# A change to a kernel

A Trainium2 kernel in raw Bass. Each change is traced through the code before it is run; then its result is given, and at the end why.

## The inputs

From the reference program:

~~~python
D_MODEL = 1024
BATCH = 1
SEQ = 512
DEPTH = 1
D_MIX = D_MODEL
D_LRU = D_MIX // 2
LRU_HEADS = 8
LRU_HEAD_DIM = D_LRU // LRU_HEADS
CONV_WIDTH = 4
LRU_C = 8.0
D_FOURIER = D_MIX - D_LRU
FOURIER_GROUPS = 4
FOURIER_GROUP_DIM = D_FOURIER // FOURIER_GROUPS
D_IN_PROJ = 2 * D_LRU + D_FOURIER
N_EXPERTS = 16
CAPACITY_FACTOR = 2
D_FF_EXPERT = 2 * D_MODEL
EPS = 1e-6
CHUNK = 64
LEFT_CHUNKS = 8
BAND_CHUNKS = LEFT_CHUNKS + 1
BAND = BAND_CHUNKS * CHUNK
N_HEADS = 8
HEAD_DIM = 64
ATTN_WIDTH = N_HEADS * HEAD_DIM
MAX_REL = 128
N_REL = CHUNK + MAX_REL
ATTN_SCALE = 1.0 / math.sqrt(HEAD_DIM)
NEG_INF = -1e30
SSM_WIDTH = 512
SSM_GROUP = 16
SSM_GROUPS = SSM_WIDTH // SSM_GROUP
SSM_STATE = 64
DT_MIN = 0.001
DT_MAX = 0.1
NORM_EPS = 1e-6
IN_COLS = 4 * ATTN_WIDTH + 2 * SSM_WIDTH + 2 * D_MODEL
SPLITS = list(np.cumsum([ATTN_WIDTH, ATTN_WIDTH, ATTN_WIDTH, ATTN_WIDTH, SSM_WIDTH, SSM_WIDTH, D_MODEL])[:])
_drawn_inputs = setup_inputs
def setup_inputs(seed=0):
    out = dict(first_inputs(seed))
    for name, value in second_inputs(seed + 1).items():
        if name != "x":
            out[name + "_2"] = value
    return out
def setup_inputs(seed=0):
    import zlib
    import numpy as np
    out = dict(_drawn_inputs(seed))
    spreads = {}
    factors = {'norm1_g': 3.136,
     'conv_b': 2.914,
     'lru_ba_f': 8.0,
     'lru_bx_f': 8.0,
     'lru_ba_b': 8.0,
     'lru_bx_b': 8.0,
     'norm2_g': 3.665,
     'normf_g': 2.712,
     'norm_gain_2': 8.0,
     'rel_bias_2': 8.0,
     'ssm_a_re_2': 64.0,
     'ssm_a_im_2': 64.0,
     'ssm_log_dt_2': 64.0,
     'ssm_b_re_2': 64.0,
     'ssm_b_im_2': 64.0,
     'ssm_c_re_2': 64.0,
     'ssm_c_im_2': 64.0,
     'b_glu_2': 53.947,
     'gate_bias_2': 40.359,
     'final_gain_2': 7.792}
    for name, (base, spread) in spreads.items():
        noise = np.random.default_rng([zlib.crc32(name.encode()), seed]).standard_normal(out[name].shape)
        drawn = base * np.exp(spread * noise) if base else spread * noise
        out[name] = __import__('jax').numpy.asarray(drawn.astype(out[name].dtype))
    for name, factor in factors.items():
        out[name] = (out[name] * factor).astype(out[name].dtype)
    return out
~~~

## The kernel

This version passes the check below. Parts that the changes do not touch are left out, as marked.

~~~python
from contextlib import ExitStack
import numpy as np
import concourse.bass as bass
from concourse import mybir
f32, f32r = mybir.dt.float32, mybir.dt.float32r
ALU = mybir.AluOpType
ACT = mybir.ActivationFunctionType
AX = mybir.AxisListType.X
P = 128
S = 512
D = 1024
TT = S // P
KT = D // P
LRU = D // 2
CT = LRU // P
CONV = 4
CONV_LEFT = CONV // 2
NE = 16
CAP = 2 * S // NE
# ... lines 20 to 29 left out
GRP, SG, NS = 32, 16, 64
T8 = P // SG
NCH = S // T8
# ... lines 33 to 41 left out
UNIT = 2048
RING = 12
RING2 = 3
B1_UNITS = 12
WIDE = 2 * UNIT
E_UNITS = 12
WIDE_RING = RING // 2
EARLY = 3
# ... lines 50 to 54 left out
TINY = -float(np.finfo(np.float32).tiny)
# ... lines 56 to 60 left out
COLS = [("g1", KT), ("g2", KT), ("gb2", KT), ("conv_w", CONV * CT), ("conv_b", CT),
# ... lines 62 to 75 left out
        self.bank_full, self.unit_used = bank_full, unit_used
# ... lines 77 to 94 left out
def build(nc, x, cols_d, cst_d, wbd_d, w_in, dft_s, earlier_d, w_out, w_gate, w_up, w_down, gf_d, w_in2, relp,
          bc_d, w_glu, w_ao, w_so, w_out2, gfin_d, out, u_dram, y_dram, x_dram, l_dram):
    with ExitStack() as ctx:
        base = (nc.sbuf_base + 31) // 32 * 32
        ends = {}
        def area(name, off, *shape, parts=P, dtype=f32):
            n = int(np.prod(shape))
            assert off >= 0 and off + n <= SBUF, (name, off + n)
            ends[name] = off + -(-n // 8) * 8
            v = nc.alloc_sbuf_tensor_at(name, [P, n], dtype, offset=base + 4 * off)[0:parts, :]
            if len(shape) == 1:
                return v
            letters = "abcd"[:len(shape)]
            return v.rearrange(f"p ({' '.join(letters)}) -> p {' '.join(letters)}",
                               **dict(zip(letters[1:], shape[1:])))
        def area_r(name, off, *shape):
            return area(name, off, *shape, dtype=f32r)
        def flat(v):
            return v.rearrange("p a b -> p (a b)")
        ring = [area(f"ring{s}", s * UNIT, UNIT) for s in range(RING)]
        ring_r = [area_r(f"ring{s}_r", s * UNIT, UNIT) for s in range(RING)]
        wide = [area(f"wide{s}", s * WIDE, WIDE) for s in range(WIDE_RING)]
        xres = area("xres", RING * UNIT, TT, D)
        nrm = area("nrm", ends["xres"], TT, D)
        hT = area("hT", ends["nrm"], KT, S)
        hT_hi = area_r("hT_hi", ends["nrm"], KT, S)
        hT_lo = area_r("hT_lo", ends["xres"], KT, S)
        added, turned_rows = nrm, xres
        hT_lo2 = area_r("hT_lo2", RING * UNIT, KT, S)
        extra = area("extra", ends["xres"], WIDE)
        cols = area("cols", ends["hT"], NCOLS)
        cst = area("cst", ends["cols"], NCST)
        stat = area("stat", ends["cst"], 64)
        hbias = area("hbias", ends["stat"], 4 * CT + 3 * KT)
        kpos = area("kpos", ends["hbias"], 2 * CT)
        kneg = area("kneg", ends["kpos"], 2 * CT)
        eps = stat[:, 63:64]
        slot_row = area("slot_row", ends["kneg"], 1, dtype=mybir.dt.uint32)
        Z = ends["slot_row"]
        ident, dft, slotrow = cst[:, 0:P], cst[:, P:3 * P], cst[:, 3 * P:3 * P + CAP]
        group_of = cst[:, 3 * P + CAP:NCST]
        def col(name, i=0, n=1):
            return cols[:, COL[name] + i:COL[name] + i + n]
        mixT = area("mixT", Z, 2 * CT, S)
# ... lines 139 to 150 stand in the diff
        fold = area("fold", ends["hi_dft"], CT, HALF)
        sin_part = area("sin_part", ends["hi_dft"], CT, HB)
        swapped = area("swapped", max(ends["fold"], ends["sin_part"]), S)
        four_hi = area_r("four_hi", 0, 2, 2, CT, P)
        four_lo = area_r("four_lo", ends["four_hi"], 2, 2, CT, P)
        mid_hi = area_r("mid_hi", ends["four_lo"], CT, P)
        mid_lo = area_r("mid_lo", ends["mid_hi"], CT, P)
        aff = area("aff", Z, TT, NE + 2)
        posT = area("posT", ends["aff"], TT, NE + 2)
        sel = area("sel", ends["posT"], TT, CAP)
        gsel = area("gsel", ends["sel"], TT, 2, CAP)
        gselT = area("gselT", ends["gsel"], TT, P)
# ... lines 163 to 167 left out
        eo = area("eo", ends["actT"], 512)
# ... lines 169 to 173 left out
        slot_x2 = area("slot_x2", 11 * UNIT, 512)
        chosenT = area_r("chosenT", ends["gsel"], S)
        slot_hi, slot_lo = (area_r(n, ends["th"] + i * 512, 512) for i, n in enumerate(("slot_hi", "slot_lo")))
        lent = area("lent", ends["xinT"], WIDE)
# ... lines 178 to 189 stand in the diff
        zaT = area("zaT", 3 * UNIT, CT, S)
        zsT = area("zsT", 11 * UNIT, CT, S)
        gaT = area("gaT", 6 * UNIT, KT, S)
        assert ends["gaT"] <= RING * UNIT
        hi_b2 = [ring_r[s] for s in B2_HI]
        att_a = area("att_a", ends["xres"], 10 * P)
        att_b = area("att_b", ends["att_a"], 6 * P)
        att_c = area("att_c", 8 * UNIT, 4 * P)
# ... lines 198 to 216 left out
        hbd = area("hbd", ends["ybuf"], 2, CGP, 2, NCH)
        tmp = area("tmp", ends["hbd"], 2, 512)
        wext = area("wext", ends["tmp"], 2, CGP, P)
        wc = area("wc", ends["wext"], 2, CGP, (T8 + 1) * SG)
        st = area("st", ends["wc"], 2, CGP, P)
        toep = area("toep", ends["st"], CG, P)
        gsT = area("gsT", ends["tmp"], KT, S)
        gfb = area("gfb", ends[f"early{EARLY - 2}"], D)
        prep = area("prep", ends["wext"], 24, GP)
        prot = area("prot", ends["prep"], 2, GP, NCH // 2)
        assert ends["gsT"] <= ends["toep"] and ends["prot"] <= ends["toep"]
        za_hi = area_r("za_hi", ends["pT"], CT, S)
        y_hi = area_r("y_hi", ends["za_hi"], CT, S)
        ga_hi = area_r("ga_hi", ends["pT"], KT, S)
        ys_hi = area_r("ys_hi", ends["bbd"], CT, S)
        za_lo, y_lo, ys_lo, ga_lo = (area_r(f"{n}_lo", ends[n] - w * S, w, S)
                                     for n, w in (("zaT", CT), ("qT", CT), ("kT", CT), ("gaT", KT)))
        assert ends["ga_hi"] <= ends["bbd"]
# ... lines 235 to 250 left out
        unit_used = sem("unit_used")
# ... lines 252 to 258 left out
        cols_in, cst_in, gf_in, rel_in = sem("cols_in"), sem("cst_in"), sem("gf_in"), sem("rel_in")
        bc_in, gfin_in = sem("bc_in"), sem("gfin_in")
        dve_step, act_step, pool_step = sem("dve_step"), sem("act_step"), sem("pool_step")
        square_sum, root_mean, normed = sem("square_sum"), sem("root_mean"), sem("normed")
        folded = sem("folded")
        pad_zero, halves, lam_ln, k_ready = (
            sem("pad_zero"), sem("halves"), sem("lam_ln"), sem("k_ready"))
        swap_in, decay_ready, gate_squared = sem("swap_in"), sem("decay_ready"), sem("gate_squared")
        conv_ready, acts_ready, m2_ready, root_ready, lru_done = (
            sem("conv_ready"), sem("acts_ready"), sem("m2_ready"), sem("root_ready"), sem("lru_done"))
        gelu_in, gelu_tanh, gt_free = sem("gelu_in"), sem("gelu_tanh"), sem("gt_free")
        soft_in, soft_out, aff_ready, pos_ready = (
            sem("soft_in"), sem("soft_out"), sem("aff_ready"), sem("pos_ready"))
        earlier_in, sel_ready, gsel_ready, tanh_ready, act_ready = (
            sem("earlier_in"), sem("sel_ready"), sem("gsel_ready"), sem("tanh_ready"), sem("act_ready"))
# ... lines 274 to 391 left out
        def read(name, ins):
            ins.then_inc(bank_read[jobs.bank(name)], 1)
# ... lines 394 to 414 left out
        split_tiles = [f"{n}{k}" for n, w in (("xT", KT), ("four", 2), ("mix", CT), ("lru", CT), ("yT", KT), ("za", CT), ("y", CT),
                                              ("ys", CT), ("ga", KT)) for k in (Y_ORDER if n == "yT" else range(w))]
# ... lines 417 to 425 left out
        def high_stands(eng, tile):
            eng.wait_ge(hi_ready, split_tiles.index(tile) + 1)
        def both_stand(eng, tile):
            if tile in jobs.of:
                was_read(eng, tile)
            else:
                eng.wait_ge(lo_ready, in_sbuf.index(tile) + 1)
# ... lines 433 to 448 left out
        def _(sp):
            def load(unit, src, inner):
                s = slot_of(unit)
                if unit >= MOE_END:
# ... lines 453 to 455 left out
                    sp.wait_ge(unit_used, last + 1)
                    if v == SLOT8_BACK:
                        sp.wait_ge(*jobs.end(f"pv{PAIRS - 1}"))
                sp.dma_start(view(unit, inner), src).then_inc(ring_full[s], 16)
            for t in range(TT):
                sp.dma_start(xres[:, t, :], x[t * P:(t + 1) * P, :]).then_inc(x_in[t], 16)
            w_in_k = w_in.rearrange("(k p) n -> p k n", p=P)
            top_rows, rest_rows = slice(0, KT // 2), slice(KT // 2, KT)
            sp.dma_start(view(0, 256)[:, top_rows, :], w_in_k[:, top_rows, 0:256]).then_inc(ring_full[0], 16)
            sp.dma_start(view(0, 256)[:, rest_rows, :], w_in_k[:, rest_rows, 0:256]).then_inc(rest_in, 16)
# ... lines 466 to 470 left out
            sp.dma_start(ring[W_DFT][:, 0:NDFT], dft_s).then_inc(ring_full[W_DFT], 16)
            w_out_m = w_out.rearrange("(m p) n -> p m n", p=P)
            load(8, w_out_m[:, 4:6, :], D)
            sp.wait_ge(unit_used, 5)
            load(9, w_out_m[:, 6:8, :], D)
            load(10, w_out_m[:, 0:2, :], D)
            def load_halves(e, m, dst, arrived, i):
                if m < KT:
                    w, j = (w_gate, w_up)[m % 2], m // 2
                    src = w[bass.ds(e, 1), 2 * j * P:(2 * j + 2) * P, :].rearrange("a (p i) n -> p (a i n)", i=2)
                else:
                    j = m - KT
                    src = w_down[bass.ds(e, 1), 4 * j * P:(4 * j + 4) * P, :].rearrange("a (p i) n -> p (a i n)", i=4)
                sp.wait_ge(half_used[i], 1)
                sp.dma_start(dst[:, 0:UNIT], src[:, 0:UNIT]).then_inc(half_full[i], 16)
                sp.wait_ge(unit_used, B1_UNITS + i + 1)
                sp.dma_start(dst[:, UNIT:WIDE], src[:, UNIT:WIDE]).then_inc(arrived, 16)
            def load_expert(e, m, dst, arrived, parts=False):
                if m < KT:
                    w, j = (w_gate, w_up)[m % 2], m // 2
                    src = w[bass.ds(e, 1), 2 * j * P:(2 * j + 2) * P, :].rearrange("a (p i) n -> p (a i n)", i=2)
                else:
                    j = m - KT
                    src = w_down[bass.ds(e, 1), 4 * j * P:(4 * j + 4) * P, :].rearrange("a (p i) n -> p (a i n)", i=4)
                    if parts and j == 2:
                        sp.dma_start(dst[:, 0:2 * D], src[:, 0:2 * D]).then_inc(down_rows[2], 16)
                        dst, src = dst[:, 2 * D:], src[:, 2 * D:]
                    elif parts:
                        sp.dma_start(dst[:, 0:2 * D], src[:, 0:2 * D]).then_inc(down_rows[0], 16)
                        sp.dma_start(dst[:, 2 * D:3 * D], src[:, 2 * D:3 * D]).then_inc(down_rows[1], 16)
                        dst, src = dst[:, 3 * D:], src[:, 3 * D:]
                sp.dma_start(dst, src).then_inc(arrived, 16)
            def load_first(n):
                q = place(n)
                load_expert(0, n, moe_ring[q], moe_full[q])
            sp.wait_ge(unit_used, 7)
            load_first(0)
            sp.wait_ge(unit_used, 8)
# ... lines 509 to 515 stand in the diff
            load_first(3)
            load_first(4)
            sp.wait_ge(unit_used, 11)
            load_first(6)
# ... lines 520 to 530 stand in the diff
                    for m in range(E_UNITS):
                        n = (r + 1) * E_UNITS + m
                        q = place(n)
                        if first and q == MOE_RING + 1:
                            load_halves(r + 1, m, moe_ring[1], moe_full[1], 1)
                            continue
                        if first:
                            sp.wait_ge(unit_used, B1_UNITS + before_in_ring[q - MOE_RING] + 1)
                        else:
                            sp.wait_ge(unit_used, i * (TURN * E_UNITS) + (B1_UNITS + n - MOE_RING + 1))
# ... lines 541 to 548 left out
            for u, c in enumerate(order):
# ... lines 550 to 554 left out
                if u == RING2 - 1:
                    for t in range(TT):
                        sp.wait_ge(between, t + 1)
                        sp.dma_start(x_dram[t * P:(t + 1) * P, :], added[:, t, :]).then_inc(x_saved, 16)
            sp.wait_ge(x_saved, 16 * TT)
            sp.wait_ge(slot_x2_out, 16)
            sp.wait_ge(*jobs.end(f"pv{PAIRS - 1}"))
            sp.dma_start(added, x_dram.rearrange("(t p) n -> p t n", p=P)).then_inc(x_back, 16)
# ... lines 563 to 567 left out
            for o in range(2 * TT):
                t, h = o // 2, slice(o % 2 * 512, o % 2 * 512 + 512)
                sp.wait_ge(final_ready, o + 1)
                sp.dma_start(out[t * P:(t + 1) * P, h], added[:, t, h]).then_inc(stored, 16)
            sp.wait_ge(stored, 16 * 2 * TT)
        @block.tensor
        def _(pe):
# ... lines 575 to 780 left out
            def expert(e, turn, r, final=False):
# ... lines 782 to 844 left out
                for j in range(4):
                    parts, two = final and j == 3, final and j == 2
# ... lines 847 to 1039 left out
        def _(act_e):
            steps = [0]
            def link(ins):
                steps[0] += 1
# ... lines 1044 to 1049 stand in the diff
                for t in range(TT):
                    act_e.wait_ge(x_in[t], 16)
                    act_e.activation(nrm[:, t, :], xres[:, t, :], ACT.Square, scale=D ** -0.5,
# ... lines 1053 to 1060 stand in the diff
                    tile_hi(hT_hi[:, k, :], bank[k][:, :], scale=col(gain, k))
            def copy_out(name, dst, src=None):
                full(act_e, name)
                read(name, act_e.activation(dst, bank[jobs.bank(name)][:, :] if src is None else src, ACT.Copy))
            def weights_hi(unit):
                loaded(act_e, unit)
                if unit == 9:
                    act_e.wait_ge(unit_used, 6)
# ... lines 1069 to 1075 stand in the diff
                    s = B2_HI[unit - M]
                    act_e.wait_ge(unit_used, last_of[s // 2] + 1)
                elif unit > M:
                    act_e.wait_ge(unit_used, unit - 1)
                act_e.activation(hi_of(unit), used(unit, ring[slot_of(unit)]), ACT.Copy).then_inc(w_hi, 1)
# ... lines 1081 to 1089 stand in the diff
            link(act_e.activation(kneg, kneg, ACT.Exp, scale=-1.0))
            act_e.activation(kneg, kneg, ACT.Ln, bias=1.0).then_inc(lam_ln, 1)
            act_e.wait_ge(pad_zero, 1)
            def project_out(n):
                copy_out(f"in{n}", lrux[:, n, CONV_LEFT:CONV_LEFT + S] if n < CT else mixT[:, n if n < 8 else n - 8, :])
            def gates(c):
                if c == 0:
                    act_e.wait_ge(k_ready, 1)
                for d in range(2):
                    tile = gt[:, d, :, :]
                    if c:
                        act_e.wait_ge(gt_free, c)
                    for j in range(2):
                        name = f"lru{c}_{2 * d + j}"
                        full(act_e, name)
                        read(name, act_e.activation(tile[:, j, :], bank[jobs.bank(name)][:, :], ACT.Tanh, scale=0.5,
                                                    bias=hbias[:, (2 * d + j) * CT + c:(2 * d + j) * CT + c + 1]))
                    was_read(act_e, f"lru{c}_{2 * d}")
                    k = CT * d + c
                    act_e.activation(tile[:, 2, :], tile[:, 0, :], ACT.Exp, scale=kpos[:, k:k + 1],
                                     bias=kpos[:, k:k + 1])
                    act_e.activation(tile[:, 3, :], tile[:, 0, :], ACT.Tanh, scale=kneg[:, k:k + 1],
                                     bias=kneg[:, k:k + 1]).then_inc(decay_ready, 1)
                    act_e.wait_ge(decay_ready, 2 * c + d + 1)
                    act_e.activation(tile[:, 0, :], tile[:, 2, :], ACT.Square).then_inc(acts_ready, 1)
            def roots_of(c):
                for d in range(2):
                    act_e.wait_ge(m2_ready, 2 * c + d + 1)
                    act_e.activation(gt[:, d, 3, :], gt[:, d, 3, :], ACT.Sqrt).then_inc(root_ready, 1)
# ... lines 1119 to 1123 left out
            def gelu_tanhs(c):
                act_e.wait_ge(gelu_in, c + 1)
                act_e.activation(lrux[:, c, 0:S], lrux[:, c, 0:S], ACT.Tanh, scale=GELU_C * GELU_A).then_inc(gelu_tanh, 1)
            def gate_out(c):
# ... lines 1128 to 1130 left out
                act_e.activation(lrux[:, c, 0:S], mixT[:, c, :], ACT.Square).then_inc(gate_squared, 1)
# ... lines 1132 to 1174 left out
            for c in range(CT):
                act_e.wait_ge(lru_done, c + 1)
                tile_hi(mix_hi[c], mixT[:, c, :])
            weights_hi(11)
            for t in range(TT):
# ... lines 1180 to 1187 left out
                if t:
                    act_e.wait_ge(square_sum, TT + t)
                else:
                    act_e.wait_ge(lru_done, CT)
                act_e.activation(squares, xres[:, t, :], ACT.Square,
                                 accum_out=stat[:, 8 + t:9 + t]).then_inc(square_sum, 1)
                if t < TT - 1:
                    turned_out((0, 1))
            copy_out("logitT", logT, bank[jobs.bank("logitT")][:, 0:P])
            act_e.wait_ge(soft_in, 1)
            act_e.activation(aff[:, :, 0:NE], aff[:, :, 0:NE], ACT.Exp).then_inc(soft_out, 1)
            copy_out("scoreT", score, bank[jobs.bank("scoreT")][0:NE, :])
            act_e.wait_ge(bank_full[0], moe_told[0] - 1)
            act_e.activation(first_rows, bank[0][:, :], ACT.Copy).then_inc(bank_read[0], 1)
            full(act_e, "posT")
            read("posT", act_e.activation(posT[:, :, 0:NE], bank[jobs.bank("posT")][:, 0:TT * NE].rearrange("p (t e) -> p t e", t=TT),
                                          ACT.Copy))
            def expert(e, final=False):
# ... lines 1206 to 1220 left out
                act_e.wait_ge(unit_used, e * E_UNITS + (B1_UNITS + KT - 1))
                for b in range(2):
                    act_e.activation(th[:, b, :], bank[1 + b][:, :], ACT.Tanh, scale=0.5).then_inc(tanh_ready, 1)
# ... lines 1224 to 1232 left out
                if not final:
                    act_e.wait_ge(unit_used, e * E_UNITS + (B1_UNITS + E_UNITS))
                    act_e.activation(eo, bank[7][:, :], ACT.Copy).then_inc(bank_read[7], 1)
# ... lines 1236 to 1242 left out
            act_e.wait_ge(unit_used, last_of[B2_HI[0] // 2] + 1)
            act_e.activation(hi_of(M)[:, 0:UNIT // 2], ring[slot_of(M)][:, 0:UNIT // 2], ACT.Copy)
            act_e.wait_ge(slot_root, 1)
            act_e.activation(slot_hi, th[:, 0, :], ACT.Copy, scale=stat[:, 50:51]).then_inc(slot_high, 1)
            act_e.activation(hi_of(M)[:, UNIT // 2:UNIT], ring[slot_of(M)][:, UNIT // 2:UNIT], ACT.Copy).then_inc(w_hi, 1)
# ... lines 1248 to 1250 left out
            act_e.activation(prep[:, 0, :], col("log_dt", 0, GP), ACT.Exp).then_inc(prep_exp, 1)
            act_e.wait_ge(prep_in, 2)
            act_e.activation(prep[:, 3, :], prep[:, 1, :], ACT.Exp).then_inc(prep_exp, 1)
            act_e.activation(prep[:, 4, :], prep[:, 1, :], ACT.Exp, scale=float(T8)).then_inc(prep_exp, 1)
            act_e.wait_ge(sin_arg, 1)
            act_e.activation(prep[:, 7, :], prep[:, 5, :], ACT.Sin, scale=0.5).then_inc(prep_sin, 1)
# ... lines 1257 to 1277 left out
            for i in range(STEPS):
# ... lines 1279 to 1290 left out
                for n in range(2):
                    name, g = f"gate{2 * i + n}", 2 * i + n
                    full(act_e, name)
                    src = bank[jobs.bank(name)][:, :]
                    if g < 2 * CT:
                        dst = (zaT if g < CT else zsT)[:, g % CT, :]
                        if g == CT:
                            act_e.wait_ge(slot_x2_out, 16)
                        act_e.activation(dst, src, ACT.Tanh, scale=0.5).then_inc(th_ready, 1)
                    else:
                        j = g - 2 * CT
                        dst = (gaT if j < KT else gsT)[:, j % KT, :]
                        if j == KT:
                            full(act_e, f"ssm{CT - 1}")
                        read(name, act_e.activation(dst, src, ACT.Tanh, scale=0.5, bias=hbias[:, 24 + j:25 + j]))
                if i % 2 == 1 and i < HEADS:
                    for b in range(3):
                        w, at = (4, 3, 3)[b] * P, (0, 4, 7)[b] * P
                        for h in (i - 1, i):
                            name = f"probT{h}_{b}"
                            copy_out(name, pTs[h % 2][:, at:at + w], bank[jobs.bank(name)][:, 0:w])
                if i % 2 == 0 and 0 < i < HEADS:
# ... lines 1313 to 1323 left out
                if i in (GELU_STEP, GELU_STEP + 1):
                    cs = range(2 * (i - GELU_STEP), 2 * (i - GELU_STEP) + 2)
                    for c in cs:
                        act_e.wait_ge(ygelu_in, c + 1)
                        act_e.activation(tmp[:, c % 2, :], tmp[:, c % 2, :], ACT.Tanh, scale=GELU_C).then_inc(ytanh, 1)
# ... lines 1329 to 1332 left out
            weights_hi(M + 22)
            for n in range(CT):
                name = f"glu{n}"
                if n == 0:
                    full(act_e, f"score{PAIRS - 1}_1")
                full(act_e, name)
                read(name, act_e.activation(ysT[:, n, :], bank[jobs.bank(name)][:, :], ACT.Tanh, scale=0.25,
                                            bias=hbias[:, 16 + CT + n:17 + CT + n]))
            weights_hi(M + 23)
            for c in range(CT):
                act_e.wait_ge(glu_ready, c + 1)
                tile_hi(ys_hi[:, c, :], ysT[:, c, :])
            for u in range(24, 27):
                weights_hi(M + u)
            for d in range(KT):
# ... lines 1348 to 1352 left out
            for o in range(2 * TT):
                was_read(act_e, f"fin{o}")
                h = slice(o % 2 * 512, o % 2 * 512 + 512)
                act_e.activation(turned_rows[:, o // 2, h], added[:, o // 2, h], ACT.Square, scale=D ** -0.5,
                                 accum_out=stat[:, 40 + o:41 + o]).then_inc(square_sum, 1)
                if o % 2:
                    t = o // 2
                    act_e.wait_ge(half_sum, t + 1)
                    act_e.wait_ge(square_sum, 2 * TT + o + 1)
                    act_e.activation(stat[:, 52 + t:53 + t], stat[:, 40 + o:41 + o], ACT.Sqrt,
                                     bias=stat[:, 48 + t:49 + t]).then_inc(deviation, 1)
        @block.gpsimd
        def _(pool):
            steps = [0]
            def link(ins):
                steps[0] += 1
                ins.then_inc(pool_step, 1)
                pool.wait_ge(pool_step, steps[0])
            def roots(n0, count0):
                for t in range(TT):
                    pool.wait_ge(square_sum, count0 + t + 1)
# ... lines 1374 to 1377 left out
            pool.memset(lrux, 0.0).then_inc(pad_zero, 1)
            link(pool.memset(stat[:, 62:63], -0.5))
            def swap(c):
                pool.wait_ge(conv_ready, c + 1)
                if c:
                    full(pool, f"lru{c - 1}_3")
                for a in range(2):
                    pool.dma_start(swapped[64 - 64 * a:128 - 64 * a, :], conv[64 * a:64 * a + 64, c, :]).then_inc(swap_in, 16)
            for c in range(CT):
                swap(c)
            pool.wait_ge(lru_done, CT)
            pool.dma_start(earlier, earlier_d).then_inc(earlier_in, 16)
            roots(8, TT)
            pool.wait_ge(unit_used, B1_UNITS + WIDE_RING + EARLY)
            pool.dma_start(gfb, gf_d.partition_broadcast(P)).then_inc(gf_in, 16)
            for t in range(TT):
                c, g = stat[:, 28 + t:29 + t], stat[:, 36 + t:37 + t]
                pool.wait_ge(x_sums, t + 1)
                link(pool.tensor_scalar(c, stat[:, 24 + t:25 + t], 1.0, EPS, ALU.mult, ALU.add))
# ... lines 1397 to 1415 left out
            pool.indirect_dma_start(x_dram.rearrange("t (a c) -> (t a) c", a=2),
                                    bass.IndirectOffsetOnAxis(ap=slot_row, axis=0), slot_x2, None).then_inc(slot_x2_out, 16)
# ... lines 1418 to 1474 left out
            for t in range(TT):
                c = stat[:, 48 + t:49 + t]
                pool.wait_ge(square_sum, 2 * TT + 2 * t + 1)
                pool.tensor_scalar(c, stat[:, 40 + 2 * t:41 + 2 * t], 1.0, EPS, ALU.mult, ALU.add).then_inc(half_sum, 1)
        @block.vector
        def _(dve):
            steps = [0]
            def link(ins):
                steps[0] += 1
                ins.then_inc(dve_step, 1)
                dve.wait_ge(dve_step, steps[0])
            def tt(out_, a, b, op):
                return dve.tensor_tensor(out_, a, b, op)
# ... lines 1488 to 1498 left out
            def tile_lo(tile, dst, src, hi):
                high_stands(dve, tile)
                tt(dst, src, hi, ALU.subtract).then_inc(lo_ready, 1)
            def scaled_lo(prefix, gain, ks, low):
                for k in ks:
                    if prefix == "xT" and k >= 3 * KT // 4:
                        full(dve, f"{prefix}{KT - 1}")
                    high_stands(dve, f"{prefix}{k}")
# ... lines 1507 to 1519 stand in the diff
            dve.wait_ge(rest_high, 1)
            weights_lo(0)
            scaled_lo("xT", "g1", range(2, KT), hT_lo)
            weights_lo(1)
            dve.tensor_scalar(hbias[:, 0:4 * CT], col("bias_lru", 0, 4 * CT), 0.5, None, ALU.mult)
            dve.tensor_scalar(hbias[:, 4 * CT:4 * CT + 3 * KT], col("b_glu", 0, 3 * KT), 0.5, None, ALU.mult)
            wr = col("w_router", 0, KT * 2 * NE).rearrange("p (k e) -> p k e", k=KT)
            tt(wr, wr, col("g2", 0, KT).unsqueeze(2).to_broadcast([P, KT, 2 * NE]), ALU.mult)
            dve.wait_ge(lam_ln, 1)
            link(dve.tensor_scalar(kpos, col("lam", 0, 2 * CT), 0.0, None, ALU.min))
            link(tt(kpos, kpos, kneg, ALU.subtract))
            link(dve.tensor_scalar(kpos, kpos, LRU_C / 2, None, ALU.mult))
            dve.tensor_scalar(kneg, kpos, -1.0, None, ALU.mult).then_inc(k_ready, 1)
            def convolved(c):
                was_read(dve, f"in{c}")
                o = conv[:, c, :]
                link(dve.tensor_scalar(o, lrux[:, c, 0:S], col("conv_w", c), col("conv_b", c), ALU.mult, ALU.add))
# ... lines 1537 to 1541 left out
            def recurrence_inputs(c):
                for d in range(2):
                    dve.wait_ge(acts_ready, 2 * c + d + 1)
                    stt(gt[:, d, 3, :], gt[:, d, 0, :], 1.0, gt[:, d, 3, :], ALU.add, ALU.mult).then_inc(m2_ready, 1)
# ... lines 1546 to 1548 left out
            def recurrence_scans(c):
# ... lines 1550 to 1556 left out
                tt(conv[:, c, :], gt[:, 0, 0, :], gt[:, 1, 0, :], ALU.add).then_inc(gt_free, 1)
# ... lines 1558 to 1573 left out
            def gated_lru(c):
                dve.wait_ge(gelu_tanh, c + 1)
                link(stt(mixT[:, c, :], lrux[:, c, 0:S], 1.0, mixT[:, c, :], ALU.add, ALU.mult))
                stt(mixT[:, c, :], mixT[:, c, :], 0.5, conv[:, c, :], ALU.mult, ALU.mult).then_inc(lru_done, 1)
            def gelu_cubes():
                for c in range(CT):
                    dve.wait_ge(gate_squared, c + 1)
                    g = lrux[:, c, 0:S]
                    stt(g, g, 1.0 / GELU_A, mixT[:, c, :], ALU.add, ALU.mult).then_inc(gelu_in, 1)
# ... lines 1583 to 1668 left out
            def gated(e):
                return tt(gsel, sel.unsqueeze(2).to_broadcast([P, TT, 2, CAP]),
                          aff[:, :, bass.ds(e, 1)].unsqueeze(3).to_broadcast([P, TT, 2, CAP]), ALU.mult)
# ... lines 1672 to 1680 left out
            dve.wait_ge(earlier_in, 16)
            full(dve, "row0")
            for t in range(TT):
                last = dve.scalar_tensor_tensor(counted, bank[jobs.bank("row0")][:, :], aff[:, t, 0:1],
                                                earlier[:, (TT - 1 - t) * P:(TT - 1 - t) * P + S], ALU.subtract, ALU.is_gt,
                                                accum_out=stat[:, 24 + t:25 + t])
                if t < TT - 1:
                    link(last)
            read("row0", last)
            was_read(dve, "row0")
# ... lines 1691 to 1697 stand in the diff
            gathered()
            top_scores(range(2, CAP // 8))
# ... lines 1700 to 1705 stand in the diff
            def slot_products(e, factor=0.5):
                for b in range(2):
                    dve.wait_ge(tanh_ready, 2 * e + (b + 1))
                    stt(th[:, b, :], th[:, b, :], 1.0, bank[1 + b][:, :], ALU.add, ALU.mult).then_inc(bank_read[1 + b], 1)
                dve.wait_ge(unit_used, e * E_UNITS + (B1_UNITS + KT))
# ... lines 1711 to 1713 left out
            def expert(e, plain=False, first=False):
# ... lines 1715 to 1718 left out
                dve.wait_ge(sel_ready, e + 2)
                if plain:
                    dve.tensor_copy(gsel, sel.unsqueeze(2).to_broadcast([P, TT, 2, CAP])).then_inc(gsel_ready, 1)
                else:
                    gated(e + 1).then_inc(gsel_ready, 1)
                filled(0, 0)
                if not plain:
                    dve.wait_ge(gsel_ready, e + 2)
                    select(e + 2).then_inc(sel_ready, 1)
# ... lines 1728 to 1746 left out
            for t in range(TT):
                for b in SCATTER[2 * t:2 * t + 2]:
                    dve.wait_ge(bank_read[b], LAST * EU[b] + moe_uses[b])
                tt(turned_rows[:, t, :], added[:, t, :], gfb, ALU.mult).then_inc(gained, 1)
# ... lines 1751 to 1755 left out
            for t in range(TT):
                dve.wait_ge(x_root, t + 1)
                stt(added[:, t, :], added[:, t, :], stat[:, 28 + t:29 + t], gfb, ALU.mult, ALU.mult).then_inc(between, 1)
# ... lines 1759 to 1943 left out
            def scores_out(p, a):
                h = 2 * p + a
                for q in range(TT):
                    b, at = SCORE_AT[a, q]
                    name, nk, dst = f"score{p}_{b}", (q + 1) * P, att_tile(a, q)
                    full(dve, name)
                    src = bank[jobs.bank(name)][:, at:at + nk]
# ... lines 1951 to 1965 left out
            for i in range(STEPS):
# ... lines 1967 to 1983 left out
                for n in range(2):
                    g = 2 * i + n
                    if g < 2 * CT:
                        name = f"gate{g}"
                        dst = (zaT if g < CT else zsT)[:, g % CT, :]
# ... lines 1989 to 2021 left out
                read(name, dve.tensor_scalar(tmp[:, 0, :], bank[jobs.bank(name)][:, :], 0.5, col("b_glu", c),
                                             ALU.mult, ALU.add))
# ... lines 2024 to 2070 left out
def lay_out(i):
# ... lines 2072 to 2082 left out
    parts = {
        "g1": tiles(f["norm1_g"]), "g2": tiles(f["norm2_g"]), "gb2": tiles(f["norm_gain_2"][0]),
        "conv_w": tiles(f["conv_w"].reshape(-1)), "conv_b": tiles(f["conv_b"]),
        "bias_lru": np.concatenate([tiles(f[n]) for n in ("lru_ba_f", "lru_bx_f", "lru_ba_b", "lru_bx_b")], 1),
        "lam": np.concatenate([tiles(f["lru_lam_f"]), tiles(f["lru_lam_b"])], 1),
        "b_glu": tiles(f["b_glu_2"][0]), "gate_b": tiles(f["gate_bias_2"][0]),
# ... lines 2089 to 2096 left out
    cols = np.concatenate([parts[n] for n, _ in COLS], 1).astype(np.float32)
# ... lines 2098 to 2112 left out
    earlier = np.where(np.arange(S + (TT - 1) * P) <= (TT - 1) * P + np.arange(P)[:, None], TINY, 0.0).astype(np.float32)
# ... lines 2114 to 2121 left out
def kernel(**inputs):
# ... lines 2123 to 2126 left out
    for name, a in lay_out(inputs).items():
        a = np.ascontiguousarray(a)
        arrays[f"in_{name}"] = a
        args.append(nc.dram_tensor(f"in_{name}", a.shape, mybir.dt.from_np(a.dtype), kind="ExternalInput").ap())
    args.append(nc.dram_tensor("out", (S, D), f32, kind="ExternalOutput").ap())
    args.append(nc.dram_tensor("u_scratch", (LRU, T8, NCH), f32, kind="Internal").ap())
    args.append(nc.dram_tensor("y_scratch", (LRU, T8, NCH), f32, kind="Internal").ap())
    args.append(nc.dram_tensor("x_scratch", (S, D), f32, kind="Internal").ap())
    args.append(nc.dram_tensor("l_scratch", (CT, P, (2 * T8 - 1) * SG), f32, kind="Internal").ap())
# ... lines 2136 to 2138 left out
~~~

## The check

Each version is built for the chip and then run in the instruction-level simulator with its race detector on. The run must end, and the outputs must be finite and agree with the reference within bounds. A version can fail by a data race, a semaphore race, a deadlock, NaN or inf, wrong values, a read of memory that it has not written, or a refusal by the build. The simulator fills memory that was never written with NaN and refuses most reads of bytes that still belong to an earlier tile. The race detector takes semaphore waits and drains, with what follows from them, as order. Queue order serves between TensorE's matmuls and transposes, except in the row-tile case below; on another engine it does not order a compute instruction's write after an earlier compute instruction's read, whatever the distance. It also counts as data races, when nothing orders them, two engines on one PSUM bank and 32-partition quadrant, reads included; two matmuls from different row tiles of one tiling mode into one bank and quadrant; and two Pool instructions in which different Q7 cores both read or both write the same 16 partitions, the cores being counted from each operand's start partition. A wait on an engine's compute instruction covers its earlier compute instructions. Most reads of SBUF or PSUM bytes last written under another tensor's name are refused, padding included.

## Change 1, to the kernel above

~~~diff
--- before.py
+++ after.py
@@ -139,12 +139,11 @@
         lrux = area("lrux", ends["mixT"], CT, S + CONV)
         conv = area("conv", ends["lrux"], CT, S)
         gt = area("gt", ends["conv"], 2, 4, S)
-        ring.append(area("ring12", ends["conv"], UNIT))
-        ring_r.append(area_r("ring12_r", ends["conv"], UNIT))
-        hi_b1 = [ring_r[9], ring_r[5], ring_r[11], area_r("hi_out", ends["conv"] + UNIT, UNIT)]
+        last_slot = ends["conv"] - 48
+        ring.append(area("ring12", last_slot, UNIT))
+        ring_r.append(area_r("ring12_r", last_slot, UNIT))
+        hi_b1 = [ring_r[9], ring_r[5], ring_r[11], area_r("hi_out", ends["nrm"] + CT * S, UNIT)]
         squares = area("squares", ends["lrux"], D)
-        earlier = area("earlier", ends["squares"], S + (TT - 1) * P)
-        assert ends["earlier"] <= ends["conv"]
         mix_hi = [hT_hi[:, g, :] for g in range(CT)] + [area_r(f"mix_hi{g}", 3 * UNIT + g * S, S) for g in range(CT)]
         mix_lo = area_r("mix_lo", Z, 2 * CT, S)
         hi_dft = area_r("hi_dft", ends["gt"], NDFT)
@@ -178,12 +177,14 @@
         assert ends["lent"] == ends["eo"]
         first_rows = area("first_rows", ends["gsel"], 512)
         early = [area(f"early{EARLY - 1}", ends["nrm"], WIDE)]
-        late = [area(f"early{i}", ends["eo"] + i * WIDE, WIDE) for i in range(EARLY - 1)]
+        late = [area("early0", ends["eo"], WIDE), area("early1", ends["ring12"], WIDE)]
+        assert ends["early0"] <= ends["ring12"]
         early += late[::-1]
-        score = area("score", ends[f"early{EARLY - 2}"], S, parts=NE)
-        rank = area("rank", ends["score"], S, parts=NE)
-        top = area("top", ends["rank"], 8, parts=NE)
-        xT = [area("xT_a", ends["mixT"], KT // 2, S), area("xT_b", ends["gt"], KT // 2, S)]
+        earlier = area("earlier", ends["early1"], S + (TT - 1) * P)
+        top = area("top", ends["earlier"], 8, parts=NE)
+        score = area("score", ends["sel"], S, parts=NE)
+        rank = area("rank", ends["gsel"], S, parts=NE)
+        xT = [area("xT_a", ends["mixT"], KT // 2, S), area("xT_b", last_slot, KT // 2, S)]
         qT = area("qT", 0 * UNIT, CT, S)
         kT = area("kT", 1 * UNIT, CT, S)
         v_s = area("v_s", 2 * UNIT, TT, LRU)
@@ -509,7 +510,10 @@
             load_first(1)
             load_expert(0, EXTRA, extra, extra_full)
             sp.wait_ge(gt_free, CT)
+            high_stands(sp, f"lru{CT - 1}")
+            both_stand(sp, f"lru{CT - 1}")
             load(11, w_out_m[:, 2:4, :], D)
+            load_first(8)
             sp.wait_ge(unit_used, 9)
             load_first(2)
             sp.wait_ge(unit_used, 10)
@@ -520,11 +524,9 @@
             sp.wait_ge(unit_used, B1_UNITS)
             load_first(7)
             sp.wait_ge(*jobs.end("logitT"))
-            load_first(8)
+            load_first(9)
             sp.wait_ge(*jobs.end("logits"))
             load_expert(0, LENT, lent, lent_full)
-            sp.wait_ge(sel_ready, 1)
-            load_first(9)
             load_halves(0, E_UNITS - 1, moe_ring[0], moe_full[0], 0)
             def load_turn(i, first=False, final=False):
                 for r in range(TURN):
@@ -1044,6 +1046,7 @@
                 ins.then_inc(act_step, 1)
                 act_e.wait_ge(act_step, steps[0])
             act_e.dma_start(cst, cst_d).then_inc(cst_in, 16)
+            act_e.dma_start(cols, cols_d).then_inc(cols_in, 16)
             def deviations():
                 act_e.wait_ge(eps_set, 1)
                 act_e.activation(stat[:, 61:62], eps, ACT.Sqrt)
@@ -1053,8 +1056,6 @@
                                      accum_out=stat[:, t:t + 1]).then_inc(square_sum, 1)
                     act_e.wait_ge(square_sum, t + 1)
                     act_e.activation(stat[:, 4 + t:5 + t], stat[:, t:t + 1], ACT.Sqrt, bias=eps).then_inc(deviation, 1)
-                    if t == 0:
-                        act_e.dma_start(cols, cols_d).then_inc(cols_in, 16)
             def scaled_hi(prefix, gain, order=range(KT)):
                 for k in order:
                     full(act_e, f"{prefix}{k}")
@@ -1069,7 +1070,7 @@
                 elif unit == 10:
                     act_e.wait_ge(unit_used, 8)
                 elif unit == 11:
-                    act_e.wait_ge(gt_free, CT)
+                    act_e.wait_ge(unit_used, 8)
                 elif unit in in_units[2:]:
                     act_e.wait_ge(unit_used, in_units[in_units.index(unit) - 2] + 1)
                 elif unit in (M, M + 1):
@@ -1081,9 +1082,9 @@
             def tile_hi(dst, src, **kw):
                 act_e.activation(dst, src, ACT.Copy, **kw).then_inc(hi_ready, 1)
             deviations()
-            act_e.wait_ge(cols_in, 16)
             loaded(act_e, 0)
             act_e.activation(hi_of(0)[:, 0:UNIT // 2], ring[0][:, 0:UNIT // 2], ACT.Copy).then_inc(w_hi, 1)
+            act_e.wait_ge(cols_in, 16)
             scaled_hi("xT", "g1")
             weights_hi(1)
             act_e.wait_ge(halves, 1)
@@ -1507,13 +1508,12 @@
                     read(f"{prefix}{k}", stt(low[:, k, :], bank[k][:, :], col(gain, k), hT_hi[:, k, :], ALU.mult,
                                              ALU.subtract))
             for t in range(TT):
-                if t == TT - 1:
-                    dve.wait_ge(cols_in, 16)
-                    link(dve.tensor_scalar(kneg, col("lam", 0, 2 * CT), -1.0, None, ALU.mult))
-                    tt(kneg, kneg, col("lam", 0, 2 * CT), ALU.max).then_inc(halves, 1)
                 dve.wait_ge(deviation, t + 1)
                 link(dve.reciprocal(stat[:, 4 + t:5 + t], stat[:, 4 + t:5 + t]))
                 dve.tensor_scalar(nrm[:, t, :], xres[:, t, :], stat[:, 4 + t:5 + t], None, ALU.mult).then_inc(normed, 1)
+            dve.wait_ge(cols_in, 16)
+            link(dve.tensor_scalar(kneg, col("lam", 0, 2 * CT), -1.0, None, ALU.mult))
+            tt(kneg, kneg, col("lam", 0, 2 * CT), ALU.max).then_inc(halves, 1)
             scaled_lo("xT", "g1", range(2), hT_lo)
             dve.wait_ge(rest_in, 16)
             dve.tensor_copy(hi_of(0)[:, UNIT // 2:UNIT], ring[0][:, UNIT // 2:UNIT]).then_inc(rest_high, 1)
@@ -1691,7 +1691,6 @@
             tt(sel, stat[:, 24:28].unsqueeze(2).to_broadcast([P, TT, CAP]),
                slotrow.unsqueeze(1).to_broadcast([P, TT, CAP]), ALU.is_equal).then_inc(sel_ready, 1)
             dve.wait_ge(sel_ready, 1)
-            gated(0).then_inc(gsel_ready, 1)
             was_read(dve, "scoreT")
             top_scores(range(2))
             dve.wait_ge(bank_full[0], moe_told[0])
@@ -1700,6 +1699,8 @@
             link(dve.tensor_scalar(score, score, -0.5, None, ALU.is_lt))
             link(dve.tensor_tensor_scan(rank, ones[0:NE, :].to_broadcast([NE, S]), score, 0.0, ALU.mult, ALU.add))
             tt(rank, rank, score, ALU.mult).then_inc(pos_ready, 1)
+            dve.wait_ge(pos_ready, 1)
+            gated(0).then_inc(gsel_ready, 1)
             was_read(dve, "posT")
             dve.wait_ge(gsel_ready, 1)
             select(1).then_inc(sel_ready, 1)
~~~

### Trace

1. Hunks in order.
- Layout A: `ring12` moves from `ends["conv"]` to `last_slot = ends["conv"] - 48`; `hi_out` moves to `ends["nrm"] + CT * S`; `earlier` leaves the conv area.
- Layout B: `early1` moves to `ends["ring12"]`; `earlier` and `top` follow it; `score` goes to `ends["sel"]`, `rank` to `ends["gsel"]`, `xT_b` to `last_slot`.
- SP A: two waits on `lru3` before `load(11)`, and `load_first(8)` moved up behind it.
- SP B: `load_first(9)` takes the place of 8 after `logitT`; the wait `sel_ready, 1` goes.
- ACT: the `cols` DMA is issued at the start; `weights_hi(11)` waits `unit_used, 8` instead of `gt_free, CT`; the `cols_in` wait comes after the first half copy of unit 0.
- DVE: the `kneg` pair moves behind the norm loop; `gated(0)` moves behind the `rank` product with a new `pos_ready` wait.

2. Addresses in words from Z. `mixT` is 0..4096, `lrux` (4*516) 4096..6160, `conv` 6160..8208, `gt` 8208..12304, with `hi_dft` from 12304. `squares` is 6160..7184. New `ring12` is 8160..10208 and new `early1` is 10208..14304. `earlier` is 14304..15200 and `top` ends at 15208. `gfb` sits at 14304..15328. The `SBUF` constant is left out, so the total cannot be formed. The move of `early1` is small, and `swapped` stands behind `hi_dft` and `fold` in the same region.

3. Can unit 11 destroy live `conv` data? The wait on `gt_free, CT` suggests that unit 11 lands in `ring12`, though `slot_of` is left out. The first 48 words of `ring12` are `conv[:, 3, 464:512]`. The fourth `gt_free` comes from `tt(conv[:, c, :], ...)`. After it, `gated_lru(3)` still reads `conv[:, 3, :]` and increments `lru_done`. So `gt_free` alone would not protect those 48 words.

4. What does `high_stands(sp, "lru3")` wait for? `split_tiles` lists xT (8), four (4, by halves), mid (1), mix (4), lru (4), so `lru3` has index 20 and the wait is `hi_ready >= 21`. The ACT loop `act_e.wait_ge(lru_done, c + 1)` then `tile_hi(mix_hi[c], mixT[:, c, :])` supplies the four lru increments, the last needing `lru_done >= 4`. That count comes on completion of the last stt in `gated_lru(3)`, which is the `conv` reader. The chain DVE read, `lru_done`, ACT, `hi_ready`, SP DMA orders the overwrite, and step 3 closes on it.

5. Do the new SP waits make a cycle? ACT issues the lru `tile_hi` loop before `weights_hi(11)`, so it does not need unit 11 first. Units 8, 9 and 10 are already queued by SP. `both_stand` needs the low part of `lru3` from DVE. No printed DVE line puts a wait on unit 11 ahead of it, but the deciding lines (1583 to 1668) are left out. The later SP loads are expert weights, used after the output projection.

6. `load_first(8)`: what is live in 10208..14304? It holds part of `gt[:, 0]`, `gt[:, 1]`, `hi_dft`, and possibly parts of `fold` and `swapped`. The `gt` readers are closed by `gt_free, 4`. The count of 21 stands behind the mix tiles, which are the Fourier outputs, so the matmuls that read the DFT tables and `fold` have finished. `swapped` feeds the lru gate matmuls, which precede the scans. `place` is left out. If 8 is `early1`, its old wait on `logitT` matches the old overlap with `xT_b`. Now `xT_b` ends at 10208, exactly where `early1` starts.

7. `load_first(9)`: `early0` starts at the end of `eo` and must end by 10208 through the new assert. It can cover `xT_a`, `xT_b`, `squares` and `ring12`. The readers of xT are the router matmuls, closed by `jobs.end("logitT")`. The dropped `sel_ready` wait guarded `earlier`, which now lies outside.

8. `earlier` at 14304 is loaded by Pool after `lru_done, CT`. The gate matmuls that read `swapped` are done by then. Any remaining overlap with `fold` depends on `NDFT` and `HALF`, and those lines are left out. `gfb` overwrites `earlier` only after `unit_used >= B1_UNITS + WIDE_RING + EARLY`. That count lies behind `sel_ready`, and so behind the row0 comparisons that read it.

9. `hi_out` now covers `hT_hi[:, 4:8]`. Its last previous readers are the in-projection matmuls. `weights_hi(11)` waits `unit_used, 8`, past the input units, and sits behind the lru loop on ACT. `mix_hi[0..3]` use only k 0 to 3, so there is no overlap. The next writer is SP's `load_first(7)` into `early2`, which starts at `ends["nrm"]`, after `unit_used >= B1_UNITS`. That count needs all four row tiles, including t = 3, so every matmul reading `hi_out` is over.

10. `score` is 512 words at `ends["sel"]`, the same bytes as `gsel`. ACT writes it, `top_scores` uses it, then `tt(rank, rank, score, ALU.mult).then_inc(pos_ready, 1)` reads it last. Is the write by `gated(0)` ordered after that read on DVE? Queue order would not do, but `dve.wait_ge(pos_ready, 1)` stands between them. Its completion covers the earlier accesses as well.

11. `rank` shares bytes with `first_rows` and `gselT`. TensorE's first transposes into bank 0 read `first_rows`, on lines left out. The scan writing `rank` follows `dve.wait_ge(bank_full[0], moe_told[0])`, a count that those transposes raise. ACT's write of `first_rows` precedes that read. A later `gselT` write follows transposes of `gsel`, and `gsel` now exists only after `pos_ready`. TensorE reading `rank` for posT comes ahead of those transposes if its queue has that order.

12. Can the late `gated(0)` deadlock TensorE? DVE needs `scoreT`, bank 0 full and `pos_ready` before it, but not posT. A cycle would need TensorE to wait `gsel_ready, 1` ahead of the scoreT or bank 0 work. The lines are left out. `select(1)` still waits `gsel_ready, 1`, so its write of `sel` stays behind the read by `gated(0)`.

13. `cols` and `kneg`: the `cols` DMA still adds one 16. ACT waits before `col("g1")` is used, and DVE waits before `lam`. `halves` is incremented after all four `normed`, none of which needs ACT's later wait on `halves`. The Trainium skill (DMA: Bandwidth & Descriptors) says that only the full increment of 16 means all data landed, and both waits ask for 16.

14. Weighing. No printed line yields a certain fault. The riskiest new access is the DMA into `ring12` over `conv[:, 3, 464:512]`; `high_stands(sp, f"lru{CT - 1}")` closes it through `lru_done`. Doubt remains on the TensorE order around `gsel_ready` and on `earlier` against the Fourier scratch. The forecast is that the version will pass.

Verdict before the run: it passes the check (chance of passing: 77 in 100).

### Result

The version failed with a data race.

~~~text
RaceCondition: Single-core race (core 0)
WRITE(xT_b_143) without proper synchronization with prior op READ(ring12_r_98) which is PE instruction #609, but this WRITE is only synchronized with PE instructions through #608.
Prior Instruction I-1411 :  PE Matmult out=[dt.float32@bank5_set:[[512, 128], [1, 512]]] in=[dt.float32r@ring12_r_98_set:[[2048, 128], [1, 512]], dt.float32r@hT_hi_82_set+1280:[[4096, 128], [1, 128]]] start_tensor_calc=False stop_tensor_calc=False tile_size=(128, 128) tile_position=(0, 0) 
Current Instruction I-5245 : ACT Activation wait:S[bank_full2]>=7 out=[dt.float32@xT_b_143_set:[[2048, 128], [512, 4], [1, 128]]] in=[dt.float32@bank2_set:[[512, 128], [1, 512]], 0, 1, 0] func=ActivationFunctionType.Copy  update:S[bank_read2]++1
~~~

## Trying a fix

The message pairs ACT's write at the start of `xT_b`, ordered only through PE #608, with PE #609, which reads `ring12_r`. The offset 1280 in `hT_hi` is 2 * 512 + 256: mix tile 2, rows of t = 2. The write fills columns 0:128 of four rows, so it is t = 0. Unit 11 thus still serves later row tiles while the first is turned. The line that puts `xT_b` on `last_slot` set it off. A delayed copy would likely stall PE over its banks; a place is needed. At `ends["xT_a"]`, `xT_b` is 6144..8192 and `ring12` starts at 8160: only row 3's columns 480:512 are shared, written at t = 3 after the last unit 11 matmul. `squares` must then leave 6160..7184. It goes to 14304..15328, and the `earlier` DMA there must follow all four squares, which `roots(8, TT)` waits for.

~~~diff
--- before.py
+++ after.py
@@ -144,5 +144,5 @@
         ring_r.append(area_r("ring12_r", last_slot, UNIT))
         hi_b1 = [ring_r[9], ring_r[5], ring_r[11], area_r("hi_out", ends["nrm"] + CT * S, UNIT)]
-        squares = area("squares", ends["lrux"], D)
+        squares = area("squares", last_slot + UNIT + WIDE, D)
         mix_hi = [hT_hi[:, g, :] for g in range(CT)] + [area_r(f"mix_hi{g}", 3 * UNIT + g * S, S) for g in range(CT)]
         mix_lo = area_r("mix_lo", Z, 2 * CT, S)
@@ -185,5 +185,5 @@
         score = area("score", ends["sel"], S, parts=NE)
         rank = area("rank", ends["gsel"], S, parts=NE)
-        xT = [area("xT_a", ends["mixT"], KT // 2, S), area("xT_b", last_slot, KT // 2, S)]
+        xT = [area("xT_a", ends["mixT"], KT // 2, S), area("xT_b", ends["xT_a"], KT // 2, S)]
         qT = area("qT", 0 * UNIT, CT, S)
         kT = area("kT", 1 * UNIT, CT, S)
@@ -1388,6 +1388,6 @@
                 swap(c)
             pool.wait_ge(lru_done, CT)
+            roots(8, TT)
             pool.dma_start(earlier, earlier_d).then_inc(earlier_in, 16)
-            roots(8, TT)
             pool.wait_ge(unit_used, B1_UNITS + WIDE_RING + EARLY)
             pool.dma_start(gfb, gf_d.partition_broadcast(P)).then_inc(gf_in, 16)
~~~

Row tiles 0 to 2 of `xT_b` end at word 8064, below `ring12` at 8160, and tile 3 follows every matmul on unit 11. `squares` takes the same span as `gfb`, so the space total does not grow, and its first write has the same `lru_done` wait that `earlier` had. The `earlier` DMA now follows square_sum 8. Left-out uses of `squares`, the Fourier scratch and a second fault hidden so far are the risks; a pass is more likely than not. Chance of passing: 72 in 100.

The patched version passed the check.

The pass confirms that taking `xT_b` off `last_slot` cures the race (the patched version was not run on a chip). `ring12` and `xT_b` still share 32 words. That those are written after the last unit 11 matmul was a guess at left-out PE lines, which the run bears out. The patch gives up the overlap of the `earlier` load with the squares. No run tested the `squares` and Pool hunks alone.

## Why change 1 failed

The rule is in the message: a write must be ordered after another engine's earlier reads of the same bytes. Before change 1 this pair needed no wait, because `ring12` lay at 8208 to 10256 and `xT_b` began at 12304. The Trainium skill's architecture page calls engines independent and unsynchronized access a real hazard, so a chip may multiply by overwritten weights (not run).

The trace in hindsight. Step 7 stops short: "The readers of xT are the router matmuls, closed by `jobs.end("logitT")`." Nothing in the message contradicts that sentence, though its "hence" does not carry, since the yT banks fill only after `logitT`; but it protects only what waits for a full yT bank or for `logitT`, such as `load_first(9)`. The step names `xT_b` and `ring12` side by side and never asks about the one's write against the other's read. The message shows the write of `xT_b` ordered only through PE #608, so it does not wait for `logitT`. It is likely made by `turned_out((0, 1))`, which stands inside the loop over t; the body of that function is left out.

The first slip is in step 2, which lists the new places but leaves out `xT_b`, although step 1 names its move to `last_slot`. Step 6 then computes "`xT_b` ends at 10208, exactly where `early1` starts" without comparing it with `ring12`, given in step 2 as 8160..10208. Two printed lines with the same offset, `area("ring12", last_slot, UNIT)` and `area("xT_b", last_slot, KT // 2, S)`, showed the alias. Step 14 therefore ranked the wrong overlap as riskiest. The chain in step 4 for `conv` holds on the printed lines, and the patched version, which keeps it, passed.

To carry over. When a layout change makes two buffers overlap, compare each pair of overlapping ranges and ask whether every write to shared bytes is ordered after the last earlier read of those bytes. In a loop over tiles, check the first tile whose write touches shared bytes against the last tile that reads them; in SBUF, writes outside the overlap need no such order, as tiles 0 to 2 in the patch show, while in PSUM two engines on one bank and 32-partition quadrant need it whatever the bytes.
